# A change to a kernel

A Trainium2 kernel in Tile. Each change is traced through the code before it is run; then its result is given, and at the end why.

## The inputs

From the reference program:

~~~python
D_MODEL = 1024
BATCH = 1
SEQ = 512
DEPTH = 2
GRID_W = 64
CTX_LEN = 256
F32 = jnp.float32
EPS = 1e-6
HEAD_DIM = 64
D_MIX = D_MODEL
W_LRU = D_MIX // 4
W_RWKV = D_MIX // 4
W_MLSTM = D_MIX // 4
W_HYENA = D_MIX - W_LRU - W_RWKV - W_MLSTM
GROUP_WIDTHS = (W_LRU, W_RWKV, W_MLSTM, W_HYENA)
H_LRU = W_LRU // HEAD_DIM
H_RWKV = W_RWKV // HEAD_DIM
H_MLSTM = W_MLSTM // HEAD_DIM
CONV_W = 4
LRU_C = 8.0
RWKV_LORA_W = 32
RWKV_LORA_A = 32
RWKV_LORA_G = 64
RWKV_GN_EPS = 64e-5
MLSTM_CHUNK = 64
HYENA_ORDER = 2
HYENA_SHORT = 3
HYENA_EMB = 33
HYENA_HID = 64
HYENA_TARGET = 1e-2
HYENA_FAST = 0.3
HYENA_SLOW = 1.5
PEER_HEADS = 8
PEER_NKEYS = 128
PEER_EXPERTS = PEER_NKEYS * PEER_NKEYS
PEER_TOPK = 16
PEER_DQ = 256
PEER_BLOCK = 128
IN_SPLITS = (W_LRU, W_LRU, W_RWKV, W_RWKV, W_RWKV, RWKV_LORA_W, RWKV_LORA_A, RWKV_LORA_G, W_MLSTM, W_MLSTM, W_MLSTM, W_MLSTM, 4 * H_MLSTM, W_HYENA, W_HYENA, W_HYENA)
D_IN = sum(IN_SPLITS)
~~~

The reference program's inputs, by name, type and shape:

~~~text
x: float32 [1, 512, 1024]
c: float32 [1, 1024]
ctx: float32 [1, 256, 1024]
c_ctx: float32 [1024]
ada_w: float32 [2, 1024, 6144]
ada_b: float32 [2, 6144]
norm1_g: float32 [2, 1024]
norm2_g: float32 [2, 1024]
w_in: float32 [2, 1024, 3216]
w_out: float32 [2, 1024, 1024]
grp_g: float32 [2, 1024]
lru_conv_w: float32 [2, 4, 256]
lru_conv_b: float32 [2, 256]
lru_wr: float32 [2, 2, 4, 64, 64]
lru_br: float32 [2, 2, 256]
lru_wi: float32 [2, 2, 4, 64, 64]
lru_bi: float32 [2, 2, 256]
lru_lam: float32 [2, 2, 256]
rwkv_mu: float32 [2, 3, 2, 256]
rwkv_w0: float32 [2, 2, 256]
rwkv_w2: float32 [2, 2, 32, 256]
rwkv_a0: float32 [2, 2, 256]
rwkv_a2: float32 [2, 2, 32, 256]
rwkv_g2: float32 [2, 64, 256]
rwkv_kk: float32 [2, 256]
rwkv_ka: float32 [2, 256]
rwkv_rk: float32 [2, 4, 64]
rwkv_ln_g: float32 [2, 256]
rwkv_ln_b: float32 [2, 256]
mlstm_conv_w: float32 [2, 4, 512]
mlstm_conv_b: float32 [2, 512]
mlstm_gate_b: float32 [2, 2, 2, 4]
hy_conv_w: float32 [2, 3, 768]
hy_conv_b: float32 [2, 768]
hy_w1: float32 [2, 33, 64]
hy_b1: float32 [2, 64]
hy_w2: float32 [2, 64, 64]
hy_b2: float32 [2, 64]
hy_w3: float32 [2, 64, 1024]
hy_freq: float32 [2, 2, 64]
hy_bias: float32 [2, 2, 256]
peer_wq: float32 [2, 1024, 2048]
peer_keys: float32 [2, 8, 2, 128, 128]
peer_u: float32 [2, 16384, 1024]
peer_v: float32 [2, 16384, 1024]
final_g: float32 [1024]
~~~

## The kernel

This version passes the check below. Parts that the changes do not touch are left out, as marked.

~~~python
import math
import numpy as np
import concourse.bacc as _bacc
import concourse.bass as bass
import concourse.tile as tile
from concourse import mybir
from concourse.bass_utils import run_bass_kernel_spmd as _run
dt = mybir.dt
F32, F32R, U32, U8 = dt.float32, dt.float32r, dt.uint32, dt.uint8
BF = dt.bfloat16
A = mybir.AluOpType
AF = mybir.ActivationFunctionType
X = mybir.AxisListType.X
PSUM, DRAM = bass.MemoryType.PSUM, bass.MemoryType.DRAM
D, SEQ, CTX, NL = 1024, 512, 256, 2
NE = 128
EPS = 1e-6
GB = 32
GJ = 4
TT = CTX + SEQ
PCOL = {}
def _layout_params():
    off = 0
    for name, n in (("norm1_g", 8), ("norm2_g", 8), ("grp_g", 8), ("ada_b", 48), ("lru_conv_w", 8), ("lru_conv_b", 2),
                    ("lru_br", 4), ("lru_bi", 4), ("lru_lam", 4), ("rwkv_mu", 12), ("rwkv_w0", 4), ("rwkv_a0", 4),
                    ("rwkv_kk", 2), ("rwkv_ka", 2), ("rwkv_rk", 2), ("rwkv_ln_g", 2), ("rwkv_ln_b", 2),
                    ("mlstm_conv_w", 16), ("mlstm_conv_b", 4), ("hy_conv_w", 18), ("hy_conv_b", 6), ("hy_bias", 4),
                    ("hy_b1", 1), ("hy_b2", 1), ("hy_freq", 2), ("gate_b", 1), ("final_g", 8)):
        PCOL[name] = (off, n)
        off += n
    return off
NP_ = _layout_params()
def _cols(a):
    return a.reshape(-1, 128).T
def prep(inp):
    f = {k: np.asarray(v) for k, v in inp.items()}
    o = {}
    tr = lambda a: np.ascontiguousarray(a.T.reshape(8, 128, -1).transpose(1, 0, 2))
    o["x"] = tr(np.concatenate([f["ctx"][0], f["x"][0]]))
    o["cc"] = tr(np.stack([f["c"][0], f["c_ctx"]]))
    par = np.zeros((128, NL, NP_), np.float32)
    for l in range(NL):
        for name, (off, n) in PCOL.items():
            if name == "final_g":
                v = _cols(f["final_g"])
            elif name in ("hy_b1", "hy_b2", "hy_freq"):
                v = np.zeros((128, n), np.float32)
                v[:64] = f[name][l].reshape(n, 64).T
            elif name == "gate_b":
                v = np.zeros((128, 1), np.float32)
                for d in range(2):
                    for g in range(2):
                        v[64 * g + 32 * d:64 * g + 32 * d + 4, 0] = f["mlstm_gate_b"][l, d, g]
            else:
                v = _cols(f[name][l])
            par[:, l, off:off + n] = v
    o["par"] = par
    o["ada_w"] = np.ascontiguousarray(f["ada_w"].reshape(NL, 8, 128, 3, 4, 512).transpose(0, 3, 1, 2, 4, 5))
    w = f["w_in"]
    wr = np.zeros((NL, D, 26 * 128), np.float32)
    wr[:, :, :19 * 128] = w[:, :, :2432]
    for d in range(2):
        for g in range(2):
            c = 19 * 128 + 64 * g + 32 * d
            wr[:, :, c:c + 4] = w[:, :, 2432 + 8 * d + 4 * g:2432 + 8 * d + 4 * g + 4]
    wr[:, :, 20 * 128:] = w[:, :, 2448:]
    ch = lambda a, m: np.ascontiguousarray(a.reshape(NL, 8, 128, m, 128).transpose(0, 3, 2, 1, 4))
    o["w_in"] = ch(wr, 26)
    o["w_out"] = ch(f["w_out"], 8)
    o["wq"] = ch(f["peer_wq"], 16)
    o["keys"] = np.ascontiguousarray(f["peer_keys"].transpose(0, 4, 1, 2, 3).reshape(NL, 128, 16, 128))
    o["U"] = np.ascontiguousarray(f["peer_u"].reshape(NL, NE, NE, 8, 128).transpose(0, 2, 4, 3, 1))
    o["V"] = f["peer_v"].reshape(NL, NE, NE, D)
    lw = np.zeros((NL, 128, 2, 2, 2, 128), np.float32)
    for g, n in enumerate(("lru_wr", "lru_wi")):
        for c in range(2):
            for s in range(2):
                lw[:, 64 * s:64 * s + 64, :, g, c, 64 * s:64 * s + 64] = f[n][:, :, 2 * c + s].transpose(0, 2, 1, 3)
    o["lru_w"] = lw
    lo = np.zeros((NL, 128, 2, 256), np.float32)
    lo[:, 0:32] = f["rwkv_w2"].transpose(0, 2, 1, 3)
    lo[:, 32:64] = f["rwkv_a2"].transpose(0, 2, 1, 3)
    lo[:, 64:128, 0] = f["rwkv_g2"]
    o["lora"] = lo
    hw = np.zeros((NL, 64, 64 + 64 + 1024), np.float32)
    hw[:, :33, :64] = f["hy_w1"]
    hw[:, :, 64:128] = f["hy_w2"]
    hw[:, :, 128:] = f["hy_w3"]
    o["hy_w"] = hw
    o.update(consts())
    return o
def _rnd(a):
    a = np.ascontiguousarray(a, np.float32)
    u = a.view(np.uint32)
    return ((u + np.uint32(0x7FF) + ((u >> np.uint32(12)) & np.uint32(1))) & np.uint32(0xFFFFF000)).view(np.float32)
def consts():
    o = {}
    for n, L in (("l", SEQ), ("c", CTX)):
        H = L // 2
        m = np.arange(H)
        def wave(odd, x2):
            k = 2 * m + odd
            ph = (np.outer(x2, k) % (4 * L)).astype(np.float64) * (np.pi / (2 * L))
            return np.cos(ph), np.sin(ph)
        d = np.zeros((128, 3, L // 128, 2, 2, H), np.float32)
        rows = lambda a: a.reshape(-1, 128, a.shape[-1]).transpose(1, 0, 2).reshape(128, -1)
        for odd in range(2):
            f0, f1 = wave(odd, 2 * m), wave(odd, 2 * m + 1)
            if odd:
                f0[1][0] = (-1.0) ** m
            else:
                f1[1][:, 0] = (-1.0) ** m
            for j in range(H // 128):
                f, mj = odd * (H // 128) + j, slice(128 * j, 128 * j + 128)
                for i in range(2):
                    for kind, w in enumerate((rows(f0[i][:, mj]), rows(f1[i][:, mj]), f1[i].T[mj])):
                        w = w.astype(np.float32)
                        d[:, kind, f, 0, i] = _rnd(w)
                        d[:, kind, f, 1, i] = w - _rnd(w)
        o["dft_" + n] = d
        pos = np.arange(L, dtype=np.float32)
        tt = pos / np.float32(L - 1)
        fr = np.linspace(1e-4, 15, 16, dtype=np.float32)
        ang = np.float32(2 * math.pi / L) * pos[:, None] * fr[None, :]
        z = np.concatenate([tt[:, None], np.cos(ang), -np.sin(ang)], -1).astype(np.float32)
        zz = np.zeros((64, L), np.float32)
        zz[:33] = z.T
        o["pos_" + n] = zz
        de = np.abs(np.linspace(math.log(1e-2) / 1.5, math.log(1e-2) / 0.3, 256, dtype=np.float32))
        win = np.exp(-tt[:, None] * de[None, :]).astype(np.float32)
        mirror = np.concatenate([[H], np.arange(L - 1, H, -1)])
        o["win_" + n] = np.ascontiguousarray(np.stack([win[:H], win[mirror]]).reshape(2, H // 128, 128, 256).transpose(2, 0, 1, 3))
    i = np.arange(128)
    msk = np.zeros((128, 2, 5, 128), np.float32)
    for d in range(2):
        before = (i[:, None] < i[None, :]) if d == 0 else (i[:, None] > i[None, :])
        incl = before | np.eye(128, dtype=bool)
        msk[:, d, 0] = before
        msk[:, d, 1] = incl
        msk[:, d, 2] = -1.0 * before
        msk[:, d, 3] = incl
        msk[:, d, 4] = np.where(incl, 0, -1e30)
    o["msk"] = msk
    lv = np.zeros((128, 3, 2, 128), np.float32)
    for k in range(3):
        b = 16 << k
        low = ((i[:, None] // (2 * b)) == (i[None, :] // (2 * b))) & ((i[:, None] // b) % 2 == 1) & ((i[None, :] // b) % 2 == 0)
        lv[:, k, 0] = low
        lv[:, k, 1] = low.T
    o["lv"] = lv
    o["eye16"] = np.tile(np.eye(16, dtype=np.float32)[None], (96, 1, 1))
    o["blk"] = (i[:, None] // 16 == np.arange(8)[None]).astype(np.float32)
    sel = np.zeros((64, 8, 128), np.float32)
    for d in range(2):
        for h in range(4):
            sel[32 * d + h, 4 * d + h] = 1
    o["sel"] = sel
    o["iota"] = np.tile(np.arange(128, dtype=np.float32).repeat(4).reshape(128, 4), (128, 1, 1))
    bd = np.zeros((128, 128), np.float32)
    bd[:64, :64] = 1
    bd[64:, 64:] = 1
    o["cst"] = np.stack([np.eye(128, dtype=np.float32), np.ones((128, 128), np.float32), bd], 1)
    first = (i == 0).astype(np.float32)
    o["nyq"] = np.stack([1 - first, first - 1, 2 * first - 1], 1)
    o["alt"] = np.concatenate([np.tile((-1.0) ** i, (128, 1)), ((-1.0) ** i)[:, None], np.zeros((128, 1))], 1).astype(np.float32)
    return o
NSP = ((2, 2, 9), (2, 2, 9))
RB = 4
RD = 1
def body(tc, I, out, dbg=None, stop=None):
    nc = tc.nc
    V, S, G, PE, SP = nc.vector, nc.scalar, nc.gpsimd, nc.tensor, nc.sync
    dbg = dbg or {}
    cnt, sec = [0], [""]
    TAGS = {}
    def T(pool, shape, d=F32, tag="t", bufs=None):
        cnt[0] += 1
        if bufs is None:
            bufs = TAGS.get(tag)
        kw = {} if bufs is None else {"bufs": bufs}
        return pool.tile(list(shape), d, name=f"{sec[0]}{tag}_{cnt[0]}", tag=tag, **kw)
    def dump(name, ap, at=None):
        if name in dbg:
            SP.dma_start(dbg[name] if at is None else dbg[name][:, at], ap)
    def tt(o, a, b, op):
        return V.tensor_tensor(o, a, b, op=op)
    def ts(o, a, s1, s2=None, op0=A.mult, op1=A.add):
        if s2 is None:
            return V.tensor_scalar(o, a, s1, None, op0=op0)
        return V.tensor_scalar(o, a, s1, s2, op0=op0, op1=op1)
    def stt(o, a, s, b, op0=A.mult, op1=A.add):
        return V.scalar_tensor_tensor(o, a, s, b, op0=op0, op1=op1)
    def act(o, i, f, scale=1.0, bias=0.0):
        return S.activation(o, i, f, bias=bias, scale=scale)
    def split(src, hi, lo):
        S.copy(hi, src)
        tt(lo, src, hi.bitcast(F32), A.subtract)
    def mm(ps, l, r, start, stop):
        PE.matmul(ps, l, r, start=start, stop=stop)
    def mm3(ps, terms):
        n = len(terms)
        for i, ((lh, ll), (rh, rl)) in enumerate(terms):
            mm(ps, ll, rh, i == 0, False)
            mm(ps, lh, rl, False, False)
            mm(ps, lh, rh, False, i == n - 1)
    def tr(ps, src):
        PE.transpose(ps, src, ident[:src.shape[0], :src.shape[0]])
    def pool(name, bufs=1, side=None, space=None):
        kw = {}
        if side is not None:
            kw["side"] = side
        if space is not None:
            kw["space"] = space
        return tc.tile_pool(name=name, bufs=bufs, **kw)
    def segs(n):
        return [(n - 512, n)] + ([(0, n - 512)] if n > 512 else [])
    with pool("keep") as kp, pool("scr", space=DRAM) as dp:
        cst = T(kp, [128, 3, 128], F32, "cst")
        SP.dma_start(cst, I["cst"])
        ident, ones, bd = cst[:, 0], cst[:, 1], cst[:, 2]
        par = T(kp, [128, NL, NP_], F32, "par")
        SP.dma_start(par, I["par"])
        mods = T(kp, [128, NL, 48, 2], F32, "mods")
        gsc = T(kp, [128, NL, 2, 8, 2], F32, "gsc")
        parts = ((0, CTX, 1), (CTX, TT, 0))
        def pc(l, name, i=0, n=1):
            off = PCOL[name][0]
            return par[:, l, off + i:off + i + n]
        def inv_sqrt(o, i, scale, eps_ap_or_val):
            act(o, i, AF.Ln, scale, eps_ap_or_val)
            act(o, o, AF.Exp, -0.5)
# ... lines 232 to 237 left out
        lvl = T(kp, [128, 3, 2, 128], U8, "lvl")
        def ada(l, rounds, wp, pp, cs, dma, bufs):
            for r in rounds:
                ps = T(pp, [128, 512], F32, "ada", 1)
                for k in range(8):
                    for q in range(4):
                        if q % 2 == 0:
                            w = T(wp, [128, 2, 512], F32, "adaw", bufs)
                            dma.dma_start(w, I["ada_w"][l, r, k, :, q:q + 2])
                        mm(ps[32 * q:32 * q + 32], cs[:, k], w[:, q % 2], k == 0, k == 7)
                sb = T(wp, [128, 512], F32, "adas", 1)
                V.tensor_copy(sb, ps)
                pt = T(pp, [128, 4, 4, 32], F32, "ada", 1)
                for j in range(4):
                    tr(pt[:, j].rearrange("p q c -> p (q c)"), sb[:, 128 * j:128 * j + 128])
                o = PCOL["ada_b"][0] + 16 * r
                for c in range(2):
                    tt(mods[:, l, 16 * r:16 * r + 16, c].rearrange("p (q j) -> p j q", q=4), pt[:, :, :, c],
                       par[:, l, o:o + 16].rearrange("p (q j) -> p j q", q=4), A.add)
                if r in (0, 2):
                    i = r // 2
                    gg = pc(l, ("norm1_g", "norm2_g")[i], 0, 8)
                    stt(gsc[:, l, i], mods[:, l, 8 + 24 * i:16 + 24 * i], 1.0, gg[:, :, None].broadcast_to((128, 8, 2)),
                        A.add, A.mult)
        def dft_part(p, n, L, kind, f):
            t = T(p, [128, 2, 2, L // 2], F32R, "dft", 2)
            G.dma_start(t, I["dft_" + n][:, kind, f])
            if kind < 2:
                t = t.rearrange("p a b (j m) -> p a b j m", m=128)
            return (t[:, 0, 0], t[:, 0, 1]), (t[:, 1, 0], t[:, 1, 1])
        def sin_(p, t, ps, frq, bias, L):
            u = T(p, [64, L], F32, "hsu")
            ts(t, ps, bias, frq, A.add, A.mult)
            magic = 1.5 * 2.0 ** 23
            ts(u, t, 1.0 / (2 * math.pi), magic, A.mult, A.add)
            ts(u, u, -magic, None, A.add)
            c1 = 6.28125
            c2 = float(np.float32(2 * math.pi - c1))
            c3 = 2 * math.pi - c1 - c2
            for c_ in (c1, c2, c3):
                stt(t, u, -c_, t)
            ts(t, t, 3.1415925, -3.1415925, A.min, A.max)
            act(t, t, AF.Sin)
        def spectrum(l, n, L, p, pp, dst_):
            sec[0] = "sp."
            NC = L // 128
            H = L // 2
            NH = H // 128
            hw = T(p, [64, 1152], F32, "hw")
            G.dma_start(hw, I["hy_w"][l])
            pos = T(p, [64, L], F32, "pos")
            G.dma_start(pos, I["pos_" + n])
            win = T(p, [128, 2, NH, 256], F32, "win")
            G.dma_start(win, I["win_" + n])
            alt = T(p, [128, 130], F32R, "alt")
            G.dma_start(alt, I["alt"])
            h1 = T(p, [64, L], F32, "h1")
            h2 = T(p, [64, L], F32, "h2")
            pcc = lambda nm, i=0: par[0:64, l, PCOL[nm][0] + i:PCOL[nm][0] + i + 1]
            P = lambda: T(pp, [128, 512], F32, "m")
            q = P()
            mm(q[0:64, :L], hw[:, 0:64], pos, True, True)
            sin_(p, h1, q[0:64, :L], pcc("hy_freq", 0), pcc("hy_b1"), L)
            q = P()
            mm(q[0:64, :L], hw[:, 64:128], h1, True, True)
            sin_(p, h2, q[0:64, :L], pcc("hy_freq", 1), pcc("hy_b2"), L)
            h2r = T(p, [64, H], F32, "h2r")
            S.copy(h2r[:, 0:1], h2[:, H:H + 1])
            S.copy(h2r[:, 1:], h2[:, H + 1:][:, ::-1])
            pl = [T(p, [128, 2, NH, 512], F32R, "pl%d" % i) for i in range(2)]
            mi = [T(p, [128, 2, NH, 512], F32R, "mi%d" % i) for i in range(2)]
            md = [T(p, [1, 512], F32R, "md%d" % i) for i in range(2)]
            aa = T(p, [128, 2, 256], F32, "haa")
            V.memset(aa, 0.0)
            for j in range(NH):
                hf = [T(p, [128, 2, 2, 256], F32, "hf%d" % i) for i in range(2)]
                for i, t in enumerate((h2, h2r)):
                    for o in range(2):
                        q = P()
                        mm(q, t[:, 128 * j:128 * j + 128], hw[:, 128 + 512 * o:640 + 512 * o], True, True)
                        tt(hf[i][:, o], q.rearrange("p (b c) -> p b c", b=2), win[:, i, j, None].broadcast_to((128, 2, 256)),
                           A.mult)
                    if i == 0 and j == 0:
                        V.memset(hf[0][0:1, :, 1], 0.0)
                    ab = T(p, [128, 2, 2, 256], F32, "hab")
                    act(ab, hf[i], AF.Abs)
                    for b in range(2):
                        tt(aa, aa, ab[:, :, b], A.add)
                for s in range(2):
                    x = T(p, [128, 2, 2, 256], F32, "hab")
                    if j == 0:
                        stt(x, hf[1], nyq[:, s:s + 1], hf[0])
                    else:
                        tt(x, hf[0], hf[1], A.subtract if s else A.add)
                    for dst, op in ((pl, A.add), (mi, A.subtract)):
                        su = T(p, [128, 2, 256], F32, "hsum", 2)
                        tt(su, x[:, :, 0], x[:, :, 1], op)
                        if s == 0 and j == 0 and dst is mi:
                            tt(su[0:1], hf[1][0:1, :, 0], hf[1][0:1, :, 1], op)
                        split(su.rearrange("p o c -> p (o c)"), dst[0][:, s, j], dst[1][:, s, j])
                if j == 0:
                    su = T(p, [128, 2, 256], F32, "hsum", 2)
                    tt(su[0:1], hf[1][0:1, :, 0], hf[1][0:1, :, 1], A.add)
                    split(su[0:1].rearrange("p o c -> p (o c)"), *md)
            nr = T(p, [128, 512], F32, "hnr")
            pa = P()
            mm(pa, ones, aa.rearrange("p o c -> p (o c)"), True, True)
            ts(nr, pa, float(L), EPS * L, A.mult, A.add)
            act(nr, nr, AF.Ln)
            act(nr, nr, AF.Exp, -1.0)
            n2 = nr.rearrange("p (o c) -> p o c", o=2)
            for f in range(NC):
                odd = f // NH
                (Ch, Sh), (Cl, Sl) = dft_part(p, n, L, 0, f)
                o = T(p, [128, 2, 2, 256], F32, "so", 2)
                q = P()
                if not odd:
                    for i in range(2):
                        mm(q, alt[0:1, 0:128], md[1 - i], i == 0, False)
                for j in range(NH):
                    mm(q, Cl[:, j], pl[0][:, odd, j], odd == 1 and j == 0, False)
                    mm(q, Ch[:, j], pl[1][:, odd, j], False, False)
                    mm(q, Ch[:, j], pl[0][:, odd, j], False, j == NH - 1)
                tt(o[:, :, 0], q.rearrange("p (o c) -> p o c", o=2), n2, A.mult)
                q = P()
                mm3(q, [((Sh[:, j], Sl[:, j]), (mi[0][:, 1 - odd, j], mi[1][:, 1 - odd, j])) for j in range(NH)])
                stt(o[:, :, 1], q.rearrange("p (o c) -> p o c", o=2), -1.0, n2, A.mult, A.mult)
                if f == 0:
                    q = P()
                    for i in range(2):
                        mm(q[0:2], alt[0:1, 0:2], md[1 - i], i == 0, False)
                    for j in range(NH):
                        for i in range(2):
                            mm(q[0:2], alt[:, 128:130], pl[1 - i][:, 0, j], False, i == 1 and j == NH - 1)
                    tt(o[0:1, :, 1], q[0:1].rearrange("p (o c) -> p o c", o=2), n2[0:1], A.mult)
                    ts(o[0:1], o[0:1], 0.5)
                SP.dma_start(dst_[:, f], o)
        spec = {}
        for l in range(NL):
            for n, L in (("l", SEQ), ("c", CTX)):
                if l == 0 or n == "l":
                    spec[l, n] = T(dp, [128, L // 128, 2, 2, 256], F32, f"spec{l}{n}")
        cs = T(kp, [128, 8, 32], F32, "cs")
        V.memset(cs, 0.0)
        with pool("pro0", side="left") as p:
            lvf = T(p, [128, 3, 2, 128], F32, "lvf")
            cc = T(p, [128, 8, 2], F32, "cc")
# ... lines 385 to 390 left out
            tt(cs[:, :, 0:2], th, cc, A.mult)
        def filters(l, ns, side, pp):
            for n, L in ns:
                with pool("sp" + n, side=side) as sp:
                    spectrum(l, n, L, sp, pp, spec[l, n])
        def rms_scale(p, pp, srcs, n, tag):
            W = srcs[0].shape[-1]
            sg = segs(W)
            ps = [T(pp, [128, 512], F32, tag) for _ in sg]
            for i, s in enumerate(srcs):
                sq = T(p, [128, W], F32, "sq", 2)
                act(sq, s, AF.Square)
                for q, (a, b) in zip(ps, sg):
                    mm(q[:, :b - a], ones, sq[:, a:b], i == 0, i == len(srcs) - 1)
            r = T(p, [128, W], F32, "rstd", 1)
            for q, (a, b) in zip(ps, sg):
# ... lines 407 to 409 left out
        def norm_mod(hp, p, pp, x, l, which, t0, tag):
            W = TT - t0
            r = rms_scale(p, pp, [x[:, k, t0:] for k in range(8)], D, tag)
            hi = T(hp, [128, 8, W], F32R, "hhi")
            lo = T(hp, [128, 8, W], F32R, "hlo")
            for k in range(8):
                t = T(p, [128, W], F32, "nt", 3)
                tt(t, x[:, k, t0:], r, A.mult)
                for a, b, ci in parts:
                    if a >= t0:
                        act(t[:, a - t0:b - t0], t[:, a - t0:b - t0], AF.Identity, gsc[:, l, which, k, ci:ci + 1],
                            mods[:, l, 24 * which + k, ci:ci + 1])
                split(t, hi[:, k], lo[:, k])
            return hi, lo
        def projector(wp, pp, src, h, tag, off=0, ks=range(8)):
            hi, lo = h
            def go(c, t0=0):
# ... lines 427 to 433 left out
                for a, b in segs(hi.shape[-1] - u):
                    ps = T(pp, [128, 512], F32, tag)
                    mm3(ps[:, :b - a], [((wh[:, k], wl[:, k]), (hi[:, k, u + a:u + b], lo[:, k, u + a:u + b]))
                                        for k in ks])
# ... lines 438 to 440 left out
        def padded(p, zd, c, tag, bufs, t0):
            xp = T(p, [128, 3, 259], F32, tag, bufs)
            G.memset(xp[:, 0:2, 0:2], 0.0)
            G.memset(xp[:, 0:3:2, 258:259], 0.0)
            if t0 == 0:
                SP.dma_start(xp[:, 0, 2:258], zd[c, :, 0:256])
            SP.dma_start(xp[:, 1, 2:259], zd[c, :, 256:513])
            SP.dma_start(xp[:, 2, 0:258], zd[c, :, 510:768])
            return xp
        def v3(ap):
            return ap.rearrange("p (s t) -> p s t", s=3)
        def conv(o, xp, taps, bias, t0):
            s0 = 0 if t0 == 0 else 1
            for i, (sh, w) in enumerate(taps):
                src = xp[:, s0:, 2 + sh:258 + sh]
                if i == 0:
                    if bias is None:
                        ts(v3(o)[:, s0:], src, w)
                    else:
                        ts(v3(o)[:, s0:], src, w, bias)
                else:
                    stt(v3(o)[:, s0:], src, w, v3(o)[:, s0:])
        def y_out(l, g, c, y, t0, yraw):
            SP.dma_start(yraw[2 * g + c, :, t0:], y[:, t0:])
            (SP.dma_start(dbg[f"ys{l}"][:, 2 * g + c, t0:], y[:, t0:]) if f"ys{l}" in dbg else None)
        def rev(ap):
            return ap[:, ::-1]
        def mix_lru(l, zd, yraw, t0, p, pp):
            sec[0] = "lru."
            lw = T(p, [128, 2, 2, 2, 128], F32, "lw")
# ... lines 471 to 489 left out
            ts(c4, z, -4.0)
            o = PCOL["lru_br"][0]
            ts(hb, par[:, l, o:o + 8], 0.5)
            for c in range(2):
                xp = padded(p, zd, c, "xp", 2, 0)
                xc = T(p, [128, TT], F32, "xc", 2)
                w = lambda j: pc(l, "lru_conv_w", 2 * j + c)
                conv(xc, xp, [(0, w(2)), (-2, w(0)), (-1, w(1)), (1, w(3))], pc(l, "lru_conv_b", c), 0)
                hs = []
                for d in range(2):
                    i = 2 * d + c
                    r = T(p, [128, TT], F32, "lr", 1)
                    ig = T(p, [128, TT], F32, "li", 1)
                    for gi, (dst, bo) in enumerate(((r, i), (ig, 4 + i))):
                        for a, b in segs(TT):
                            ps = T(pp, [128, 512], F32, "m")
                            mm(ps[:, :b - a], lw[:, d, gi, c], xc[:, a:b], True, True)
                            act(dst[:, a:b], ps[:, :b - a], AF.Tanh, 0.5, hb[:, bo:bo + 1])
                    t = T(p, [128, TT], F32, "lt", 1)
# ... lines 509 to 531 left out
        CH = (list(range(6)), [1, 0, 5, 4, 3, 2])
        def bcast(ap, n):
            return ap[:, None].broadcast_to((ap.shape[0], n, ap.shape[1]))
        def rwkv_prep(l, zd, t0, pp, p):
            sec[0] = "rp."
            W = TT - t0
            R = lambda shape: T(pp, shape, F32, "r")
# ... lines 539 to 560 left out
            for c in range(2):
                AR = [T(p, [128, 2, TT], F32, "AR%d" % d) for d in range(2)]
                BC = [T(p, [128, 2, TT], F32, "BC%d" % d) for d in range(2)]
# ... lines 564 to 676 left out
                for d in range(2):
                    N = T(p, [96, 16, 16], F32, "N%d" % d)
                    G.dma_start(N, nd[:, :, d].rearrange("b m i c -> (b m) i c"))
                    Y = T(p, [96, 16, 2, 16], F32, "Y%d" % d)
# ... lines 681 to 707 left out
        def rwkv_chain(l, c, t0, stt_, y, p, pp, qp):
            c0 = t0 // 128
            R = lambda shape: T(pp, shape, F32, "r")
# ... lines 711 to 717 left out
            def inverse(step):
# ... lines 719 to 722 left out
                E = T(qp, [128, 2, 4, 128], F32, "abcr", RB)
# ... lines 724 to 736 left out
                XZ = T(qp, [128, 2, 2, 2, 128], F32, "XZ", RB)
# ... lines 738 to 824 left out
        def rwkv_out(l, t0, n, stt_, y, p, pp, tag, yh, yl):
            sec[0] = "ro."
            P = lambda shape: T(pp, shape, F32, tag)
# ... lines 828 to 860 left out
        def alternate(*gens):
            gens = [g if isinstance(g, tuple) else (0, g) for g in gens]
            i = 0
            while gens:
                gens = [(n, g) for n, g in gens if i < n or next(g, gens) is not gens]
                i += 1
        def colmajor(ap, t0):
            return ap.rearrange("p (c r) -> p r c", r=8)
        def mix_mlstm(l, zd, yraw, t0, p0, pp, side):
            sec[0] = "ml."
            c0 = t0 // 128
            P = lambda shape, b=None: T(pp, shape, F32, "m")
# ... lines 873 to 944 left out
            p = tc.alloc_tile_pool(name="mxm2", bufs=1, side=side)
# ... lines 946 to 964 left out
            for c in range(2):
                vt = T(p, [128, TT], F32, "mxc", 1)
                SP.dma_start(vt, zd[15 + c])
                for j in range(6):
# ... lines 969 to 972 left out
                    S.copy(va[:, j, 2 * c:2 * c + 2, 0:64], q[:, 0].rearrange("p (h v) -> p h v", v=64))
                    S.copy(kn[:, j, c], q[:, 1])
            so = T(p, [128, 2, TT], F32, "so")
            for c in range(2):
# ... lines 977 to 980 left out
            G.memset(st, 0.0)
            hs = T(p, [128, 6, 4, 64], F32, "mhs")
            seen = set()
            for step in range(6):
                for d in range(2):
                    j = CH[d][step]
                    tk = slice(128 * j, 128 * j + 128)
                    o4 = lambda q: 64 * (q % 2) + 32 * d
                    gc = lambda q, h: cols[:, j, q // 2, o4(q) + h:o4(q) + h + 1]
                    g4 = lambda q, w: cols[:, j, q // 2, o4(q):o4(q) + 4, None].broadcast_to((128, 4, w))
                    if j >= c0:
                        pb = P([128, 4, 128])
                        for h in range(4):
                            mm(pb[:, h], sel[:, 4 * d + h], bm[:, tk], True, True)
                        E = T(p, [128, 4, 128], F32, "mE", 2)
                        for h in range(4):
# ... lines 997 to 999 left out
                        for s in range(2):
                            bs = slice(64 * s, 64 * s + 64)
                            p1 = P([128, 2, 256])
                            for c in range(2):
                                mm(p1[:, c, 0:128], qk[bs, 2 + c, tk], qk[bs, c, tk], True, True)
                                mm(p1[:, c, 128:193], qk[bs, c, tk], st[bs, d, c], True, True)
                            tt(E[:, s::2], p1[:, :, 0:128], E[:, s::2], A.mult)
                            tt(t2[:, s::2], p1[:, :, 128:193], g4(2, 65)[:, s::2], A.mult)
                        p2 = P([128, 4, 65])
                        for h in range(4):
                            mm(p2[:, h], E[:, h], va[:, j, h], True, True)
                        tt(t2, p2, t2, A.add)
                        dn = T(p, [128, 4, 1], F32, "mdn", 2)
# ... lines 1013 to 1015 left out
                        if j in seen:
                            tt(t2[:, :, 0:64], t2[:, :, 0:64], dn.broadcast_to((128, 4, 64)), A.mult)
                            tt(hs[:, j], hs[:, j], t2[:, :, 0:64], A.add)
                        else:
                            tt(hs[:, j], t2[:, :, 0:64], dn.broadcast_to((128, 4, 64)), A.mult)
                        seen.add(j)
                    if step < 5:
# ... lines 1023 to 1025 left out
                        for h in range(4):
                            bs = slice(64 * (h % 2), 64 * (h % 2) + 64)
                            mm(p4[bs, h // 2], kn[:, j, h // 2, bs], wv[:, h], True, True)
                        for h in range(4):
                            bs = slice(64 * (h % 2), 64 * (h % 2) + 64)
                            stt(st[bs, d, h // 2], st[bs, d, h // 2], dec[bs, j, 32 * d + h:32 * d + h + 1],
                                p4[bs, h // 2])
            for j in range(c0, 6):
                tk = slice(128 * j, 128 * j + 128)
                q = P([128, 2, 128])
                for c in range(2):
                    tr(q[:, c], hs[:, j, 2 * c:2 * c + 2].rearrange("p h v -> p (h v)"))
                tt(so[:, :, tk], q, so[:, :, tk], A.mult)
            for c in range(2):
                y = T(p, [128, TT], F32, "mxp", 2)
                if t0 == 0:
                    S.copy(y[:, :CTX], so[:, c, :CTX])
                S.copy(y[:, CTX:].rearrange("p (r c) -> p r c", c=64), colmajor(so[:, c, CTX:], t0))
                y_out(l, 2, c, y, t0, yraw)
            p.release()
        def mix_hyena(l, n, zd, ydst, p, pp):
            sec[0] = "hy."
            L, base = (SEQ, CTX) if n == "l" else (CTX, 0)
            NC = L // 128
            H = L // 2
            NH = H // 128
            P = lambda shape: T(pp, shape, F32, "m")
            u = T(p, [128, 6, L], F32, "hu")
            for s in range(6):
# ... lines 1055 to 1057 left out
                SP.dma_start(xp[:, 1:L + 1], zd[20 + s, :, base:base + L])
                w = lambda j: pc(l, "hy_conv_w", 6 * j + s)
                ts(u[:, s], xp[:, 1:L + 1], w(1), pc(l, "hy_conv_b", s))
                stt(u[:, s], xp[:, 0:L], w(0), u[:, s])
                stt(u[:, s], xp[:, 2:L + 2], w(2), u[:, s])
            for o in range(2):
                eo = T(p, [128, 2, 2, H], F32, "heo")
                for s in range(2):
                    tt(eo[:, s], u[:, 0:2, 0:H], u[:, 0:2, H:][:, :, ::-1], A.subtract if s else A.add)
                vh = T(p, [128, NH, 2, 256], F32R, "hvh")
                vl = T(p, [128, NH, 2, 256], F32R, "hvl")
                for j in range(NH):
                    q = P([128, 2, 256])
                    for s in range(2):
# ... lines 1072 to 1076 left out
                for f in range(NC):
                    odd = f // NH
                    sp = T(p, [128, 2, 256], F32, "hsp", 2)
                    SP.dma_start(sp, spec[l, n][:, f, o])
                    q = P([128, 2, 256])
                    (Ch, Sh), (Cl, Sl) = dft_part(p, n, L, 1, f)
                    for i, (h_, l_) in enumerate(((Ch, Cl), (Sh, Sl))):
                        s = odd ^ i
                        mm3(q[:, i], [((h_[:, j], l_[:, j]), (vh[:, j, s], vl[:, j, s])) for j in range(NH)])
                    t = T(p, [128, 2, 2, 256], F32, "hyt", 1)
                    tt(t[:, 0], q, sp, A.mult)
# ... lines 1088 to 1099 left out
                for f in range(NC):
                    odd = f // NH
                    (Ch, Sh), (Cl, Sl) = dft_part(p, n, L, 2, f)
                    for c in range(2):
                        cs_ = slice(128 * c, 128 * c + 128)
                        for i, (h_, l_) in enumerate(((Ch, Cl), (Sh, Sl))):
                            yh_, yl_ = yh[:, i, f, cs_], yl[:, i, f, cs_]
                            g = qs[c][:, odd ^ i]
                            mm(g, yl_, h_, f == 0 and i == 0, False)
                            mm(g, yh_, l_, False, False)
                            mm(g, yh_, h_, False, f == NC - 1 and i == 1)
                for c in range(2):
                    z = T(p, [128, L], F32, "hz", 2)
                    d_ = T(p, [128, H], F32, "hzd", 2)
                    S.copy(d_, qs[c][:, 1])
                    tt(z[:, 0:H], qs[c][:, 0], d_, A.add)
                    tt(z[:, H:][:, ::-1], qs[c][:, 0], d_, A.subtract)
# ... lines 1117 to 1119 left out
        ZORD = [10, 6, 7, 8, 9, 4, 5, 0, 1, 2, 3, 19, 13, 14, 15, 16, 11, 12, 17, 18] + list(range(20, 26))
        ZCTX = {0, 1, 6, 7, 8, 9, 10, 13, 14, 15, 16, 19}
        def mixers(l, xin):
            first = l == 0
            t0 = 0 if first else CTX
            zd = T(dp, [26, 128, TT], F32, "zd%d" % l)
            yraw = T(dp, [8, 128, TT], F32, "yraw%d" % l)
            xp_, x = xin
            psA = tc.alloc_tile_pool(name="psA", bufs=2, space=PSUM, side="right")
            if first:
                adq = tc.alloc_tile_pool(name="adq", bufs=1, space=PSUM, side="left")
            sec[0] = ""
            if first:
                for k in range(8):
                    SP.dma_start(x[:, k], I["x"][:, k])
                adp = tc.alloc_tile_pool(name="ad0", bufs=1, side="right")
                ada(0, (0,), adp, adq, cs, SP, 8)
            pf = tc.alloc_tile_pool(name="psF", bufs=3, space=PSUM, side="left")
            filters(l, [("l", SEQ)], "left", pf)
            if first:
                adp.release()
            sec[0] = ""
            hp = tc.alloc_tile_pool(name="mxh", bufs=1, side="right")
            with pool("mxn", side="right") as np_:
                h = norm_mod(hp, np_, psA, x, l, 0, 0, "z")
            if first:
                filters(l, [("c", CTX)], "left", pf)
            pf.release()
            xp_.release()
            psR = tc.alloc_tile_pool(name="psR", bufs=5 if first else 6, space=PSUM, side="left")
            qp = tc.alloc_tile_pool(name="rwp", bufs=1, side="left")
            wp = tc.alloc_tile_pool(name="mxw", bufs=2, side="right")
            proj = projector(wp, psA, I["w_in"][l], h, "z")
            def z_rows(cs_):
                sec[0] = "z."
                for c in cs_:
                    u0 = 0 if first or c in ZCTX else CTX
                    zt = T(wp, [128, TT], F32, "zt", 2)
                    for a, b, ps in proj(c, u0):
                        if 11 <= c < 20 and a >= CTX:
                            S.copy(zt[:, a:b].rearrange("p (c r) -> p r c", r=8), ps.rearrange("p (r c) -> p r c", c=64))
                        else:
                            S.copy(zt[:, a:b], ps)
                    SP.dma_start(zd[c, :, u0:], zt[:, u0:])
            z_rows(ZORD[:7])
# ... lines 1165 to 1170 left out
            lp = tc.alloc_tile_pool(name="rw", bufs=1, side="right")
            rwkv_load(l, rw, lp)
            psB = tc.alloc_tile_pool(name="psB", bufs=2, space=PSUM, side="right")
            adp = tc.alloc_tile_pool(name="adp", bufs=1, side="right") if first else None
            qp = tc.alloc_tile_pool(name="rwl", bufs=2, side="left")
            if first:
                sec[0] = "ada."
                ada(0, (1, 2), adp, adq, cs, G, 2)
# ... lines 1179 to 1183 left out
            with pool("mxy", side="right") as p:
                yd_ = [T(p, [128, TT], F32, "hyd%d" % c) for c in range(2)]
                for n in ("l", "c"):
                    if n == "l" or first:
                        a, b = (CTX, TT) if n == "l" else (0, CTX)
                        with pool("hy" + n, side="right") as hp:
                            mix_hyena(l, n, zd, [y[:, a:b] for y in yd_], hp, psB)
                for c in range(2):
                    y_out(l, 3, c, yd_[c], t0, yraw)
            if first:
                adp.release()
            sec[0] = "mrg."
            p = tc.alloc_tile_pool(name="mrg", bufs=1, side="right")
# ... lines 1197 to 1210 left out
            (inv0, rec0), (inv1, rec1) = (rwkv_chain(l, c, t0, rw, ry, lp, psR, qp) for c in range(2))
            out = lambda n, pp, tag: rwkv_out(l, t0, n, rw, ry, lp, pp, tag, yh, yl)
            alternate(inv0(0), inv1(0))
            for step in range(5):
                gens = [rec0(step), inv0(step + 1), inv1(step + 1), (RD, rec1(step))]
                if step == 2 and first:
                    gens.append(out((0, 1), psR, "r"))
                alternate(*gens)
            alternate(rec0(5), rec1(5), out((3, 4), psR, "r"))
            qp.release()
            psR.release()
            if first:
                adq.release()
            psO = tc.alloc_tile_pool(name="psO1", bufs=6, space=PSUM, side="left")
            xp_ = tc.alloc_tile_pool(name="xx", bufs=1, side="left")
            x = T(xp_, [128, 8, TT], F32, "x")
            for k in range(8):
                G.dma_start(x[:, k, t0:], I["x"][:, k] if first else xd[:, k, t0:])
            alternate(out((2, 5), psO, "O"))
            sec[0] = "mrg."
# ... lines 1231 to 1238 left out
            psO.release()
            dump(f"xm{l}", x)
            return xp_, x
        def peer(l, xin):
            xp_, x = xin
            t0 = 0 if l == 0 else CTX
            W = TT - t0
            NT = W // 128
            NB = W // GB
# ... lines 1248 to 1250 left out
            hp = tc.alloc_tile_pool(name="ph", bufs=1, side="left")
            psS = tc.alloc_tile_pool(name="psS", bufs=3, space=PSUM, side="left")
            psQ = tc.alloc_tile_pool(name="psQ", bufs=1, space=PSUM, side="right")
            with pool("pnrm", side="right") as np_:
                hi, lo = norm_mod(hp, np_, psS, x, l, 1, t0, "S")
            def s_part(j, up):
                ur = T(up, [128, 8, 128], F32, "ur", 2)
                SP.dma_start(ur, I["U"][l, j])
                uh = T(up, [128, 8, 128], F32R, "uh", 2)
                ul = T(up, [128, 8, 128], F32R, "ul", 2)
                split(ur, uh, ul)
                g = T(up, [128, W], F32, "pa", 2)
                for a, b in sg:
                    ps = T(psS, [128, 512], F32, "S")
                    mm3(ps[:, :b - a], [((uh[:, k], ul[:, k]), (hi[:, k, a:b], lo[:, k, a:b])) for k in range(8)])
                    act(g[:, a:b], ps[:, :b - a], AF.Gelu_apprx_tanh)
                return g
            up = tc.alloc_tile_pool(name="up", bufs=2, side="left")
            ahead = [0]
            def s_ahead(n):
                sec[0] = "d."
                for j in range(ahead[0], ahead[0] + n):
                    S.dma_start(Ad[j], s_part(j, up))
                ahead[0] += n
                sec[0] = "rt."
            sec[0] = "rt."
            rp = tc.alloc_tile_pool(name="rt", bufs=1, side="right")
            sv = T(rp, [128, NT, 16, 16], F32, "sv")
            sif = T(rp, [128, NT, 2, 8, 16, 2], BF, "sif")
            with pool("rq", side="right") as p:
# ... lines 1281 to 1283 left out
                for hc in range(16):
                    q = T(p, [128, W], F32, "q", 2)
                    for a, b, ps in proj(hc, t0):
                        S.copy(q[:, a - t0:b - t0], ps)
                    s = T(p, [128, NT, 128], F32, "s", 2)
                    for a in range(0, NT, 2):
                        ps = T(psQ, [128, 2, 128], F32, "k", 3)
                        for t in range(a, a + 2):
                            mm(ps[:, t - a], q[:, 128 * t:128 * t + 128], keys[:, hc], True, True)
                        S.copy(s[:, a:a + 2], ps)
                    si = T(p, [128, NT, 16], U32, "si", 2)
                    for t in range(NT):
# ... lines 1296 to 1301 left out
            with pool("rg", side="right") as p:
# ... lines 1303 to 1306 left out
                for t in range(NT):
                    s_ahead(NSP[l][0] + (NSP[l][2] if t == 0 else 0))
                    svh = sv[:, t].rearrange("p (h c) k -> p h c k", c=2)
                    cand = T(p, [128, 8, 112], F32, "cand", 1)
# ... lines 1311 to 1388 left out
            psO = tc.alloc_tile_pool(name="psO", bufs=5, space=PSUM, side="right")
            with pool("pw", side="right") as p:
                pend = []
                def flush():
                    for k in range(8):
                        ks = slice(128 * k, 128 * k + 128)
                        for a, b in sg:
                            ps = T(psO, [128, 512], F32, "O")
                            mm3(ps[:, :b - a], [((vh[:, ks], vl[:, ks]), (ah[:, a:b], al[:, a:b]))
                                                for vh, vl, ah, al in pend])
                            ci = 1 if a + t0 == 0 else 0
                            stt(x[:, k, t0 + a:t0 + b], ps[:, :b - a], mods[:, l, 40 + k, ci:ci + 1],
                                x[:, k, t0 + a:t0 + b])
                    pend.clear()
# ... lines 1403 to 1434 left out
        def final(xin):
            xp_, x = xin
            with pool("fin", side="left") as p, pool("finp", space=PSUM) as pp:
                r = rms_scale(p, pp, [x[:, k, CTX:] for k in range(8)], D, "f")
                for k in range(8):
                    t = T(p, [128, SEQ], F32, "ft", 3)
                    stt(t, x[:, k, CTX:], pc(0, "final_g", k), r, A.mult, A.mult)
                    SP.dma_start(out[k], t)
            xp_.release()
        def seq():
            xp_ = tc.alloc_tile_pool(name="x0", bufs=1, side="left")
            x = T(xp_, [128, 8, TT], F32, "x")
            xin = xp_, x
            for l in range(NL):
                xin = mixers(l, xin)
                if stop != f"m{l}":
                    xin = peer(l, xin)
                if stop in (f"m{l}", f"p{l}"):
                    xin[0].release()
                    return
            final(xin)
        seq()
def kernel(**inputs):
    arrays = prep(inputs)
    nc = _bacc.Bacc("TRN2", target_bir_lowering=False, num_devices=1)
    I = {n: nc.dram_tensor(f"in_{n}_dram", a.shape, dt.from_np(a.dtype), kind="ExternalInput").ap()
         for n, a in arrays.items()}
    out = nc.dram_tensor("out_0_dram", (8, 128, SEQ), F32, kind="ExternalOutput").ap()
    with tile.TileContext(nc) as tc:
        body(tc, I, out)
    nc.finalize()
    r = _run(nc, [{f"in_{n}_dram": a for n, a in arrays.items()}], core_ids=[0])
    y = r.results[0]["out_0_dram"]
    return np.ascontiguousarray(y.reshape(D, SEQ).T).reshape(1, SEQ, D)
~~~

## The check

Each version is built for the chip and then run in the instruction-level simulator with its race detector on. The run must end, and the outputs must be finite and agree with the reference within bounds. A version can fail by a data race, a semaphore race, a deadlock, NaN or inf, wrong values, a read of memory that it has not written, or a refusal by the build. The simulator fills memory that was never written with NaN and refuses most reads of bytes that still belong to an earlier tile. Tile gives a tile its slot at its first write; tiles of one tag take their slots in the order in which the code first writes them, while other ready work may be reordered; a deadlock over slots is found when the kernel is built.

## Change 1, to the kernel above

~~~diff
--- before.py
+++ after.py
@@ -164,7 +164,7 @@
     o["nyq"] = np.stack([1 - first, first - 1, 2 * first - 1], 1)
     o["alt"] = np.concatenate([np.tile((-1.0) ** i, (128, 1)), ((-1.0) ** i)[:, None], np.zeros((128, 1))], 1).astype(np.float32)
     return o
-NSP = ((2, 2, 9), (2, 2, 9))
+NSP = (2,2,9),(2,2,9)
 RB = 4
 RD = 1
 def body(tc, I, out, dbg=None, stop=None):
@@ -345,6 +345,7 @@
             ts(nr, pa, float(L), EPS * L, A.mult, A.add)
             act(nr, nr, AF.Ln)
             act(nr, nr, AF.Exp, -1.0)
+            dump("nr", nr) if n == "c" else None
             n2 = nr.rearrange("p (o c) -> p o c", o=2)
             for f in range(NC):
                 odd = f // NH
@@ -1135,7 +1136,10 @@
                 adp = tc.alloc_tile_pool(name="ad0", bufs=1, side="right")
                 ada(0, (0,), adp, adq, cs, SP, 8)
             pf = tc.alloc_tile_pool(name="psF", bufs=3, space=PSUM, side="left")
-            filters(l, [("l", SEQ)], "left", pf)
+            if first:
+                filters(l, [("l", SEQ)], "left", pf)
+            else:
+                filters(l, [("l", SEQ)], "left", pf)
             if first:
                 adp.release()
             sec[0] = ""
@@ -1143,7 +1147,7 @@
             with pool("mxn", side="right") as np_:
                 h = norm_mod(hp, np_, psA, x, l, 0, 0, "z")
             if first:
-                filters(l, [("c", CTX)], "left", pf)
+                filters(l, [("l", SEQ)], "left", pf)
             pf.release()
             xp_.release()
             psR = tc.alloc_tile_pool(name="psR", bufs=5 if first else 6, space=PSUM, side="left")
~~~

### Trace

1. Hunks in order.
 - `NSP`: the same tuple of tuples without outer parentheses.
 - `spectrum`: adds `dump("nr", nr) if n == "c" else None`; touches `nr` (tag `hnr`) and possibly an SP DMA.
 - `mixers`, first `filters`: an `if first/else` with the same call in both arms; touches pool `spl`, PSUM pool `psF`, DRAM tile `spec[l,"l"]`.
 - `mixers`, second `filters` (only when `first`): the argument goes from `("c", CTX)` to `("l", SEQ)`; touches SBUF pool `sp...`, `psF`, and which `spec` tile is written.

2. `NSP`. `(2,2,9),(2,2,9)` is a tuple of two triples. `NSP[l][0]` is 2 and `NSP[l][2]` is 9 for both layers, as before. No behaviour moves.

3. `dump`. Does it add a DMA from `nr` to an unknown target? `dump` acts only `if name in dbg`, and `kernel` calls `body(tc, I, out)`, so `dbg = dbg or {}` is empty. No instruction is emitted, whatever `n` is.

4. First `filters`. With l=0 and with l=1 both arms issue `filters(l, [("l", SEQ)], "left", pf)`. The instruction stream there is identical, with `adp` released afterwards only for the first layer.

5. Second `filters`, space. `spectrum` at L=512 now runs while `mxh` is live on the right. With H=256, NH=2, NC=4, per-partition bytes are: hw 4608, pos 2048, win 4096, alt 520, h1+h2 4096, h2r 1024, pl 16384, mi 16384, md 4096, haa 2048, hf 8192, hab 4096, hsum 4096, hnr 2048, dft 8192, so 8192, hsu 2048. The sum is 92168. `x` adds 24576, and `hhi` plus `hlo` add 2·8·768·4 = 49152. That makes 165896; the printed `keep` tiles add only a few KiB. The Trainium skill's SBUF page gives about 208 KiB usable per partition, 212992 bytes, so roughly 40 KB remain. No space refusal appears here.

6. Second `filters`, operands and PSUM. Shapes are those of the first call: `q[0:64, :L]` is 512 fp32, one bank, tag `m` with 3 slots in `psF`. Each operand has already been legal in the earlier call.

7. Second write of `spec[0,"l"]`. `SP.dma_start(dst_[:, f], o)` runs for f=0, 1, 2, 3 in the first call and again in the second. Could the two writes to the same DRAM bytes race? Both go through one tile, and Tile tracks write-after-write on its access history and emits the waits. The values are equal as well: same weights, same `l`. The later reads in `mix_hyena` depend on the last writers. This place closes on that tracking.

8. Who now writes `spec[0,"c"]`? The tile is still made: `if l == 0 or n == "l"` gives keys (0,"l"), (0,"c"), (1,"l"). The only writer of any `spec` tile in the printed code is `SP.dma_start(dst_[:, f], o)` in `spectrum`, reached through `filters` with `spec[l, n]`. Calls now are l=0 "l", l=0 "l" again, l=1 "l". The key (0,"c") gets no write at all.

9. Is `spec[0,"c"]` still read? In `mixers`, `for n in ("l", "c")` with `if n == "l" or first` calls `mix_hyena(0, "c", ...)`. There L=256, NC=2, and for o=0, f=0 the line `SP.dma_start(sp, spec[l, n][:, f, o])` reads `spec[0,"c"][:, 0, 0]`; the last trip is o=1, f=1. All four trips read bytes with no writer. Part of `mix_hyena` is left out, but this read and its key are printed, and lines left out of `mixers` would have to hold an unseen filter call to change it; the printed old call was the one supplying "c".

10. Consequence. The tile has no write at all. The read therefore meets a tile with no contents: either it is refused as a read of unwritten memory, or the bytes are the NaN fill. If the bytes came through, `tt(t[:, 0], q, sp, A.mult)` would spread NaN into the context rows of `yd_`. The read itself comes before that product.

11. Weighing. Steps 2 to 7 leave space, order and operands intact. The missing writer of step 8 is certain on every schedule and is met first at the DMA of step 9. A NaN later on, or a complaint by the build about a tile without a write, are the lesser alternatives. The forecast is a failure by reading memory that was never written.

Verdict before the run: it reads memory that it has not written, or goes out of bounds (chance of passing: 2 in 100).

### Result

The version produced NaN or inf.

~~~text
NonfiniteError: spec0c_9_74 has 65536 nan elements, 100%
~~~

## Why change 1 failed

Another version passed the same check. Against the failing version (the hunks that bear on the fault; 9 others are left out):

~~~diff
--- before.py
+++ after.py
@@ -1147,7 +1138,7 @@
             with pool("mxn", side="right") as np_:
                 h = norm_mod(hp, np_, psA, x, l, 0, 0, "z")
             if first:
-                filters(l, [("l", SEQ)], "left", pf)
+                filters(l, [("c", CTX)], "left", pf)
             pf.release()
             xp_.release()
             psR = tc.alloc_tile_pool(name="psR", bufs=5 if first else 6, space=PSUM, side="left")
~~~

The second `filters` call, under `if first`, changed from `("c", CTX)` to `("l", SEQ)`. In the printed code, the only writer of a `spec` tile is `SP.dma_start(dst_[:, f], o)` in `spectrum`. `filters` now reaches it twice for `spec[0, "l"]` (four DMAs each time) and never for `spec[0, "c"]`.

The tile is still declared, and `mix_hyena(0, "c", ...)` still reads it with `SP.dma_start(sp, spec[l, n][:, f, o])`. By the check's stated rule, unwritten memory holds NaN. One such read covers 128 × 2 × 256 = 65536 elements. This equals the message's count at 100%, while the whole tile is 128 × 2 × 2 × 2 × 256 = 262144. So the message fits a single slice, likely the first read (f=0, o=0).

In the repair, `filters(l, [("c", CTX)], "left", pf)` restores the writer, and that is the cure. In the passing kernel this same call protected the read.

A chip would be harmed too (not run): the code never stores the context filter, so the long convolution of the context would use whatever bytes were in DRAM.

The trace in hindsight. The cause was right, but the reported class was not the one forecast: the run stopped on NaN, which step 11 ranked below a refused read. Steps 8 and 9 decided it: no call writes `spec[0,"c"]`, and the four reads remain.

False step: 11, "A NaN later on, or a complaint by the build" as "the lesser alternatives"; NaN in `spec0c_9_74` itself is what was reported, and the build did not refuse. Step 10 left this open, and the result settles it: the NaN fill was met at the tile. A slip in step 10: the context lies in columns of `yd_`, `y[:, 0:CTX]`, not in rows. Step 5's 92168 and 165896 bytes recount correctly. Step 9 rests partly on left-out lines of `mixers` and `mix_hyena`, and says so.

To carry over. When a change alters the arguments of a call that fills one of several keyed DRAM tiles, list the keys that are written and the keys that are read. A key that is still read but no longer written yields the simulator's NaN fill.
